# A change to a kernel

A Trainium2 kernel in raw Bass. Each change is traced through the code before it is run; then its result is given, and at the end why.

## The inputs

From the reference program:

~~~python
D_MODEL = 1024
BATCH = 1
SEQ = 512
DEPTH = 2
DEC_BATCH = 8
DEC_SEQ = 1
PAST_LEN = 2048
PAGE_SIZE = 128
N_META = 16
N_HEADS = 8
HEAD_DIM = 64
N_KV_HEADS = 4
GROUP = N_HEADS // N_KV_HEADS
ROT_DIM = HEAD_DIM // 4
ROPE_THETA = 500000.0
ATT_W = N_HEADS * HEAD_DIM
KV_W = N_KV_HEADS * HEAD_DIM
N_IDX_HEADS = 8
IDX_DIM = 64
IDX_ROT_DIM = IDX_DIM // 4
IDX_W_SCALE = (N_IDX_HEADS * IDX_DIM) ** -0.5
TOPK_MAX = 256
QBLOCK = 128
N_REC_HEADS = 4
REC_KEY_DIM = 128
REC_VAL_DIM = 128
REC_W = N_REC_HEADS * REC_KEY_DIM
REC_V = N_REC_HEADS * REC_VAL_DIM
REC_CHUNK = 64
D_FF = -(-8 * D_MODEL // (3 * 256)) * 256
EPS = 1e-6
SPLIT_SIZES = (ATT_W, KV_W, KV_W, N_IDX_HEADS * IDX_DIM, IDX_DIM, N_IDX_HEADS,
               REC_W, REC_W, REC_V, REC_V, D_MODEL, D_MODEL)
D_IN = sum(SPLIT_SIZES)
kernel_name = "meta_dsa_hgrn2_gated_hybrid_step"
_drawn_inputs = setup_inputs
def setup_inputs(seed: int = 0) -> dict:
    key = jax.random.key(seed)
    ks = jax.random.split(key, 24)
    f32 = jnp.float32
    n_pages = PAST_LEN // PAGE_SIZE
    n_pool = (DEC_BATCH * n_pages * 5) // 4
    def nrm(k, shape, scale):
        return jax.random.normal(k, shape, f32) * scale
    def gain(k, shape):
        return 1.0 + 0.01 * jax.random.normal(k, shape, f32)
    page_table = jax.random.permutation(ks[7], n_pool)[:DEC_BATCH * n_pages].reshape(DEC_BATCH, n_pages).astype(jnp.int32)
    return {
        "x_prompt": nrm(ks[0], (BATCH, SEQ, D_MODEL), 1.0),
        "x_sample": nrm(ks[1], (DEC_BATCH, DEC_SEQ, D_MODEL), 1.0),
        "cache_k": nrm(ks[2], (DEPTH, n_pool, PAGE_SIZE, N_KV_HEADS, HEAD_DIM), 1.0),
        "cache_v": nrm(ks[3], (DEPTH, n_pool, PAGE_SIZE, N_KV_HEADS, HEAD_DIM), 1.0),
        "cache_idx_k": nrm(ks[4], (DEPTH, n_pool, PAGE_SIZE, IDX_DIM), 1.0),
        "state_rec": nrm(ks[5], (DEPTH, DEC_BATCH, N_REC_HEADS, REC_KEY_DIM, REC_VAL_DIM), 0.5),
        "page_table": page_table,
        "meta_tokens": nrm(ks[6], (N_META, D_MODEL), 1.0),
        "w_in": nrm(ks[8], (DEPTH, D_MODEL, D_IN), D_MODEL ** -0.5),
        "norm_mix": gain(ks[9], (DEPTH, D_MODEL)),
        "q_norm": gain(ks[10], (DEPTH, HEAD_DIM)),
        "k_norm": gain(ks[11], (DEPTH, HEAD_DIM)),
        "lb_raw": nrm(ks[12], (DEPTH, REC_W), 0.1),
        "rec_norm": gain(ks[13], (DEPTH, REC_VAL_DIM)),
        "w_pa": nrm(ks[14], (DEPTH, ATT_W, D_MODEL), ATT_W ** -0.5),
        "w_pb": nrm(ks[15], (DEPTH, REC_V, D_MODEL), REC_V ** -0.5),
        "w_o": nrm(ks[16], (DEPTH, D_MODEL, D_MODEL), D_MODEL ** -0.5),
        "norm_ffn": gain(ks[17], (DEPTH, D_MODEL)),
        "w_gu": nrm(ks[18], (DEPTH, D_MODEL, 2 * D_FF), D_MODEL ** -0.5),
        "w_down": nrm(ks[19], (DEPTH, D_FF, D_MODEL), D_FF ** -0.5),
    }
def setup_inputs(seed=0):
    import zlib
    import numpy as np
    out = dict(_drawn_inputs(seed))
    spreads = {}
    factors = {'norm_mix': 4.014, 'q_norm': 8.0, 'k_norm': 5.218, 'rec_norm': 8.0, 'norm_ffn': 4.936}
    for name, (base, spread) in spreads.items():
        noise = np.random.default_rng([zlib.crc32(name.encode()), seed]).standard_normal(out[name].shape)
        drawn = base * np.exp(spread * noise) if base else spread * noise
        out[name] = __import__('jax').numpy.asarray(drawn.astype(out[name].dtype))
    for name, factor in factors.items():
        out[name] = (out[name] * factor).astype(out[name].dtype)
    return out
~~~

## The kernel

This version passes the check below. Parts that the changes do not touch are left out, as marked.

~~~python
def constants():
    import numpy as np
    P, T, TP = 128, 536, 528
    parts, where, at = [], {}, 0
    def add(name, a):
        nonlocal at
        full = np.zeros((P, a.shape[1]), np.float32)
        full[: a.shape[0]] = a
        where[name] = (at, a.shape[0], a.shape[1])
        parts.append(full)
        at += a.shape[1]
    i = np.arange(P)
# ... lines 13 to 54 left out
def build(nc, t, out):
# ... lines 56 to 60 left out
    ds = bass.ds
    P = 128
# ... lines 63 to 65 left out
    TP = NP + META
    T = TP + NB
    HT = T // 2
    KT = DM // P
    NPOOL, PAGE, PAGES, PAST = 160, 128, 16, 2048
    TOPK_P, TOPK_S = 128, 256
    EPS, NEG, PICKED = 1e-6, -1e30, -3e38
    IDX_SCALE = (8 * 64) ** -0.5
    ATT_SCALE = 64 ** -0.5
    TILES = [(128 * j, min(128, TP - 128 * j)) for j in range(5)]
    TILES_ALL = TILES[:4] + [(512, 24)]
    WIDTH = [128, 256, 384, 512, 528]
    SC_AT = [0, 0, 256, 640, 1152]
    HALVES = [64, 32, 16, 8, 4, 2, 1]
    A_TILES = [12, 8, 9, 10, 11, 4, 5, 6, 7, 0, 1, 2, 3]
    UA, UB, UM, UO = 0, 16, 32, 64
    HID = [12, 10]
    UG = [72, 112]
    UD = [96, 132]
    UNITS = 148
    OA, OB, OM, OO = 0, 14, 30, 62
    OG = [70, 102]
    OD = [94, 122]
    OUTS = 130
    items = ["norm1", ("rope", 12)]
# ... lines 91 to 99 left out
    items += [("key_turn", 0)]
    for r in range(8):
        if r < 7:
            items.append(("key_turn", r + 1))
        items.append(("key_dots", r))
    items += ["new_score"]
    items += [("dots", j, h) for j in range(1, 5) for h in range(8)]
# ... lines 107 to 113 stand in the diff
              ("sel_dots", 2), ("sel_dots", 3)]
    items += ["sel_rows", "sel_probs", "sel_pv", "sel_swap"]
    for lev in range(8):
        items += [("level", lev, 0), ("level", lev, 1)] + ([("level_tail", lev)] if lev >= 3 else [])
    items += [("v_turn", c) for c in range(5)] + ["v_sample", "k_sample"]
    for c in range(5):
        items += [("decayed", c), ("rec_out", c), ("state", c)]
# ... lines 121 to 130 left out
    with ctx:
        def sb(name, shape, dt=f32):
            return ctx.enter_context(nc.sbuf_tensor(name, shape, dt))
        def sem(name):
            return ctx.enter_context(nc.semaphore(name))
        x = sb("x", [P, KT, T])
        normed = sb("normed", [P, 2, KT, T], f32r)
        raw = [sb(f"raw{i}", [P, 8, P]) for i in range(4)]
        w_hi = [sb(f"w_hi{i}", [P, 8, P], f32r) for i in range(2)]
# ... lines 140 to 146 left out
        state = sb("state", [P, 4, P])
        last_decay = sb("last_decay", [P, 4, 5])
        pages_i = sb("pages_i", [P, 1], i32)
# ... lines 150 to 167 stand in the diff
        row_base = sb("row_base", [P, 1])
        s_tok = sb("s_tok", [NB, 328])
        w_tok = sb("w_tok", [P, 5, 8])
# ... lines 171 to 183 left out
        row_st = sb("row_st", [P, 2, 4])
# ... lines 185 to 193 left out
        TB = T * 4
# ... lines 195 to 203 left out
        sc = place("sc", [P, 1680], o); o_sc = o; o += 1680 * 4
# ... lines 205 to 219 left out
        E = place("E", [P, 2, TP], o_ss)
# ... lines 221 to 245 left out
        hidden = place("hidden", [P, 2, 12, T], 0, f32r)
        silu = place("silu", [P, T], 24 * TB)
        act_f = place("act_f", [P, T], 25 * TB)
# ... lines 249 to 251 left out
        acc = [ctx.enter_context(nc.psum_tensor(f"acc{i}", [P, 2, 512], f32)) for i in range(2)]
# ... lines 253 to 255 left out
        def halves(ap):
            return ap.rearrange("p (a b) -> p a b", a=2)
# ... lines 258 to 260 left out
        raw_ready = [sem(f"raw_ready{i}") for i in range(4)]
        hi_done, lo_done = sem("hi_done"), sem("lo_done")
        unit_done = sem("unit_done")
# ... lines 264 to 269 stand in the diff
            "page_rows_ready pages_gathered0 pages_gathered1 pages_used key_turned index_done dots_done topk sample_topk found_part bounds_exp x_turned "
            "weights_ready count_ready count_done list_part mask_counts page_counts slots_ready flag_ready "
            "masks_ready setup picks_ready rows_ready k_gathered v_gathered row_mask exps probs att_hi att_lo q_sel_ready "
# ... lines 273 to 275 left out
            "x_updated silu_done act_done hid_hi hid_lo layer_begun held y_ready y_stored0 y_stored1").split()}
# ... lines 277 to 279 left out
        def hold(eng):
            eng.sem_inc(S["held"], 1)
        def slot_of(item):
            return ITEM[item] % 2
        def wait_filled(eng, L, item):
            eng.wait_ge(filled[ITEM[item] % 2], L * (ITEMS // 2) + ITEM[item] // 2 + 1)
            return work[ITEM[item] % 2][:, :]
        def wait_drained(eng, L, item):
            eng.wait_ge(drained[ITEM[item] % 2], L * (ITEMS // 2) + ITEM[item] // 2 + 2)
# ... lines 289 to 299 left out
        def wait_unit(eng, L, u):
            eng.wait_ge(unit_done, L * UNITS + u + 3)
        def take(ins, o):
            ins.then_inc(taken[o % 2], 1)
        def store_state(sync, L, h):
            wait(sync, "s0_ready", L, 32, 8 * h + 8)
            sync.dma_start(out[9][ds(L, 1), :, h, :, :].rearrange("l b k v -> k (l b) v"), s0[:, h % 2, :, :])\
# ... lines 307 to 310 left out
        @block.sync
        def _(sync):
# ... lines 313 to 318 stand in the diff
                sync.sem_inc(taken[i], 1)
                sync.sem_inc(drained[i], 1)
# ... lines 321 to 339 left out
            with sync.Fori(0, DEPTH) as L:
                def load(u, q, slot, src, kt):
                    sync.wait_ge(hi_done, L * UNITS + u + 1)
                    sync.wait_ge(lo_done, L * UNITS + u + 1)
                    if isinstance(u, int):
                        hold(sync)
                    sync.dma_start(raw[slot][:, 0:kt, :], src).then_inc(raw_ready[slot], 16)
                def cols(w, col, lo=0, kt=KT):
                    return w[ds(L, 1), lo * P:(lo + kt) * P, ds(col, P)].rearrange("l (k p) n -> p (l k) n", p=P)
# ... lines 349 to 353 left out
                for n, tile in enumerate(A_TILES):
                    load(n, n // 4, n % 4, cols(t["w_in"], tile * P), KT)
                for n in range(13, 16):
                    sync.wait_ge(lo_done, L * UNITS + n + 1)
                    sync.sem_inc(raw_ready[n % 4], 16)
# ... lines 359 to 364 stand in the diff
                for dst, lo, n in ((kp, 0, 256), (vp, 256, 256), (kip, 512, 64)):
                    d = dst[ds(L, 1), 0, :, :].rearrange("l t c -> (l t) c")
# ... lines 367 to 369 left out
                for dst, lo, n in ((ksm, 0, 256), (vsm, 256, 256), (kism, 512, 64)):
                    sync.dma_start(dst[ds(L, 1), :, 0, :].rearrange("l b c -> (l b) c"), tok[16:24, 4, lo:lo + n])\
                        .then_inc(S["tok_stored"], 16)
                for h in range(4):
# ... lines 374 to 383 left out
                    if h == 0:
                        wait(sync, "state_ready", L, 20, 20)
                        sync.dma_start(out[5][ds(L, 1), 0, :, :, :].rearrange("l h k v -> k (l h) v"), state[:, :, :])\
                            .then_inc(S["state_stored"], 16)
                    if h >= 1:
# ... lines 389 to 399 stand in the diff
                for part in range(2):
                    n0 = 12 * part
                    with sync.Fori(0, HID[part] // 2) as g:
                        for i in range(4):
                            col = (i % 2) * DFF + (n0 + i // 2) * P
                            load(UG[part] + g * 4 + i, UG[part] // 4 + g, i, cols(t["w_gu"], g * 256 + col), KT)
                    kt = HID[part] // 2
# ... lines 407 to 425 left out
            sync.wait_ge(S["state_stored"], 16 * DEPTH + 16)
        @block.gpsimd
# ... lines 428 to 439 stand in the diff
                pool.wait_ge(S["page_rows_ready"], L * 8 + 8)
                pages = t["cache_idx_k"].rearrange("l g (q s) d -> (l g q) (s d)", q=4)
                def gather_pages(q):
                    if q >= 2:
                        wait(pool, "pages_used", L, 4, q - 1)
                    hold(pool)
                    pool.indirect_dma_start(idx_pages[:, q % 2, :], None, pages,
                                            bass.IndirectOffsetOnAxis(page_rows[:, q:q + 1].bitcast(u32), 0))\
                        .then_inc(S[f"pages_gathered{q % 2}"], 16)
# ... lines 449 to 466 stand in the diff
                    rows = src.rearrange("l g s n d -> (l g s) (n d)")
                    for i in range(16):
                        pool.indirect_dma_start(dst[:, i, :], None, rows,
                                                bass.IndirectOffsetOnAxis(row_idx[:, i:i + 1].bitcast(u32), 0))\
# ... lines 471 to 487 stand in the diff
            def transpose(dst, src):
                k = src.shape[0]
                return pe.transpose(dst, src, ident[0:k, 0:k])
# ... lines 491 to 499 left out
            with pe.Fori(0, DEPTH) as L:
                def begin(item):
                    pe.wait_ge(drained[slot_of(item)], L * (ITEMS // 2) + ITEM[item] // 2 + 1)
                    return work[slot_of(item)][:, :]
                def finish(mm, item):
                    mm.then_inc(filled[slot_of(item)], 1)
                def unit(u, s, kt, mov, k0, o, q, start=True, stop=True):
                    pe.wait_ge(lo_done, L * UNITS + u + 5)
                    if start:
                        pe.wait_ge(taken[o], L * (OUTS // 2) + q + 1)
# ... lines 510 to 517 left out
                    mm.then_inc(unit_done, 1)
# ... lines 519 to 536 left out
                pe.drain().then_inc(unit_done, 3)
                def rope_item(n):
# ... lines 539 to 541 left out
                    else:
                        pe.wait_ge(taken[0], L * (OUTS // 2) + 8)
                        pe.wait_ge(taken[1], L * (OUTS // 2) + 8)
# ... lines 545 to 632 left out
                mm = pe.matmul(ps[:, 0:1], C("page_before"), counts[:, 0:1], start=True, stop=True)
                finish(mm, "starts")
                with pe.Fori(0, 8) as g:
                    for i in range(2):
                        unit(UB + g * 2 + i, i, KT, normed, 0, i, OB // 2 + g)
# ... lines 638 to 644 stand in the diff
                    for c in range(0, WIDTH[j], 512):
# ... lines 646 to 652 stand in the diff
                    ps = begin(("turn", h, j))
                    wait(pe, "probs", L, 40, e + 1)
                    hold(pe)
                    for c in range(j + 1):
                        w = min(P, WIDTH[j] - c * P)
                        mm = transpose(ps[0:w, c * P:c * P + n], E[0:n, h % 2, c * P:c * P + w])
                    finish(mm, ("turn", h, j))
                def pv(n2, j):
                    r0, n = TILES[j]
                    ps = begin(("pv", n2, j))
                    for s in range(2):
                        h = 2 * n2 + s
                        wait_drained(pe, L, ("turn", h, j))
                        for c in range(j + 1):
                            w = min(P, WIDTH[j] - c * P)
# ... lines 668 to 677 stand in the diff
                    if n2 == 0:
                        ps = begin("new_flag")
                        wait(pe, "flag_ready", L, 1, 1)
                        mm = pe.matmul(ps[0:NB, 0:1], C("page_row"), unpicked[:, :], start=True, stop=True)
                        finish(mm, "new_flag")
# ... lines 683 to 834 left out
                for part in range(2):
# ... lines 836 to 838 left out
                    kt = HID[part] // 2
                    wait(pe, "hid_lo", L, 22, 12 if part == 0 else 22)
                    wait(pe, "hid_hi", L, 22, 12 if part == 0 else 22)
# ... lines 842 to 846 left out
                if ITEM.get("none") is not None:
                    pe.wait_ge(drained[1], L * (ITEMS // 2) + ITEMS // 2)
                    hold(pe)
                    pe.drain().then_inc(filled[1], 1)
# ... lines 851 to 857 left out
        def _(act):
# ... lines 859 to 867 left out
            with act.Fori(0, DEPTH) as L:
                so = Order(act, S["scalar_order"], L, SCA)
                def drain_to(dst, item, func=ACT.Copy, src=None, **kw):
                    ps = wait_filled(act, L, item)
                    act.activation(dst, ps if src is None else src, func, **kw).then_inc(drained[slot_of(item)], 1)
                def norm(item, w):
# ... lines 874 to 882 left out
                        act.activation(sq[:, k % 2, :], x[:, k, :], ACT.Square).then_inc(S["squares"], 1)
                    drain_to(halves(std[:, :]), item, ACT.Sqrt, pair(work[slot_of(item)]), scale=1.0 / DM, bias=eps[:, 0:1])
# ... lines 885 to 895 stand in the diff
                        act.wait_ge(taken[1], L * (OUTS // 2) + 8)
                    else:
# ... lines 898 to 903 left out
                for m, n in enumerate(order):
                    if m >= 1:
                        wait(act, "qk_normed", L, 6, m)
                    drain_to(halves(std[:, :]), ("sumsq", n), ACT.Sqrt, pair(work[slot_of(("sumsq", n))]),
# ... lines 908 to 915 left out
                drain_to(s_tok[:, :], "sample_tokens", src=work[slot_of("sample_tokens")][0:NB, 0:328])
                for j, (r0, n) in enumerate(TILES_ALL):
                    drain_to(tok[0:n, j, :], ("tokens", j), src=work[slot_of(("tokens", j))][0:n, 0:584])
                drain_to(swapped[:, :, :].rearrange("p a b -> p (a b)"), "swapped", src=work[slot_of("swapped")][:, 0:64])
                drain_to(new_tmp[:, :], "new_key_dots", ACT.Relu, work[slot_of("new_key_dots")][0:NB, 0:64])
# ... lines 921 to 928 left out
                key_turn(0)
                for r in range(8):
# ... lines 931 to 936 stand in the diff
                        m = (j - 1) * 8 + h
                        if m >= 2:
                            wait(act, "dots_done", L, 32, m - 1)
                        w = WIDTH[j]
                        drain_to(relu_buf(m, n, w), ("dots", j, h), ACT.Relu, work[slot_of(("dots", j, h))][0:n, 0:w])
                wait(act, "index_done", L, 9, 9)
# ... lines 943 to 948 stand in the diff
                    for j in range(5):
                        n, w = TILES[j][1], WIDTH[j]
                        for s in range(2):
                            e = n2 * 10 + j * 2 + s
                            wait(act, "row_mask", L, 40, e + 1)
                            act.activation(E[0:n, s, 0:w], E[0:n, s, 0:w], ACT.Exp, bias=row_st[0:n, s, 1:2],
                                           accum_out=row_st[0:n, s, 2:3]).then_inc(S["exps"], 1)
                        for s in range(2):
                            h = 2 * n2 + s
                            ps = wait_filled(act, L, ("turn", h, j))
                            if j < 4:
                                act.activation(pT[:, s, 0:j + 1, 0:n], ps[:, 0:(j + 1) * P].rearrange("p (c t) -> p c t", t=P),
                                               ACT.Copy).then_inc(drained[slot_of(("turn", h, j))], 1)
                            else:
                                so(act.activation(pT[:, s, 0:4, 0:n], ps[:, 0:512].rearrange("p (c t) -> p c t", t=P)[:, :, 0:n],
                                                  ACT.Copy))
                                act.activation(pT[0:16, s, 4, 0:n], ps[0:16, 512:512 + n], ACT.Copy)\
                                    .then_inc(drained[slot_of(("turn", h, j))], 1)
                        r0 = TILES[j][0]
                        drain_to(A[:, n2, r0:r0 + n], ("pv", n2, j), src=work[slot_of(("pv", n2, j))][:, 0:n])
# ... lines 969 to 977 left out
                for n in range(4):
                    wait(act, "att_ready", L, 4, 4)
                    act.wait_ge(S["tok_stored"], L * 144 + 144)
                    act.activation(att_hl[:, 0, n, :], A[:, n, :], ACT.Copy).then_inc(S["att_hi"], 1)
# ... lines 982 to 988 left out
                for c in range(5):
                    n = TILES[c][1]
                    drain_to(v_tok[0:n, c, :], ("v_turn", c), src=work[slot_of(("v_turn", c))][0:n, 0:512])
                drain_to(v_s[:, :], "v_sample", src=work[slot_of("v_sample")][0:NB, 0:512])
                drain_to(k_s[:, :], "k_sample", src=work[slot_of("k_sample")][0:NB, 0:512])
# ... lines 994 to 1005 left out
                for c, (r0, n) in enumerate(TILES):
                    if c >= 2:
                        wait_filled(act, L, ("state", c - 2))
                    drain_to(decayed[0:n, c % 2, :], ("decayed", c), src=work[slot_of(("decayed", c))][0:n, 0:512])
                    ps = work[slot_of(("rec_out", c))][:, 0:512].rearrange("p (h t) -> p h t", t=P)[:, :, 0:n]
                    drain_to(B[:, 8:12, r0:r0 + n], ("rec_out", c), src=ps)
                for h in range(4):
                    drain_to(B[:, 8 + h, TP:T], ("rec_sample", h), src=work[slot_of(("rec_sample", h))][:, 0:NB])
# ... lines 1014 to 1022 left out
                for h in range(4):
                    if h >= 1:
                        wait(act, "rec_f", L, 4, h)
                    drain_to(halves(std[:, :]), ("rec_sumsq", h), ACT.Sqrt, pair(work[slot_of(("rec_sumsq", h))]),
# ... lines 1027 to 1029 left out
                for h in range(4):
                    wait(act, "rec_f", L, 4, 4)
                    act.activation(rec_hl[:, 0, h, :], B[:, 8 + h, :], ACT.Copy).then_inc(S["rec_hi"], 1)
                wait(act, "rec_lo", L, 4, 4)
# ... lines 1034 to 1052 stand in the diff
                act.wait_ge(filled[j % 2], DEPTH * (ITEMS // 2) + j // 2 + 1)
                if j >= 2:
                    act.wait_ge(S[f"y_stored{j % 2}"], 16 * (j // 2))
                else:
                    act.wait_ge(unit_done, DEPTH * UNITS + 2)
                act.activation(y_rows[0:n, j % 2, :], work[j % 2][0:n, :], ACT.Copy).then_inc(S["y_ready"], 1)
                act.wait_ge(S["y_ready"], j + 1)
                act.sem_inc(drained[j % 2], 1)
# ... lines 1061 to 1066 stand in the diff
            vec.memset(row_base[:, :], 0.0)
            vec.wait_ge(S["loads_ready"], 304)
            vec.tensor_copy(level_mask[:, :, :], level_f[:, :, :])
            vec.tensor_copy(pages_f[:, :], pages_i[:, :]).then_inc(S["par_ready"], 1)
            vec.wait_ge(S["par_ready"], 1)
            TS(page_base[:, :], pages_f[:, :], float(PAGE), 1.0, ALU.mult, ALU.add).then_inc(S["masks_ready"], 1)
# ... lines 1073 to 1078 left out
            vec.drain().then_inc(S["masks_ready"], 1)
# ... lines 1080 to 1092 left out
            TS(params[:, :, 23:27], params[:, :, 19:23], -1.0, 1.0, ALU.mult, ALU.add).then_inc(S["setup"], 1)
            vec.wait_ge(S["setup"], 14)
            vec.wait_ge(S["par_ready"], 1)
            TS(page_rows_f[:, :], C("iota")[:, 0:4], 0.0, None, ALU.mult).then_inc(S["setup"], 1)
            vec.wait_ge(S["setup"], 15)
            for q in range(4):
                TS(page_rows_f[:, q:q + 1], pages_f[:, :], 4.0, float(q), ALU.mult, ALU.add).then_inc(S["setup"], 1)
            vec.wait_ge(S["setup"], 19)
            vec.wait_ge(S["x_ready"], KT)
            with vec.Fori(0, DEPTH) as L:
                vo = Order(vec, S["vector_order"], L, VEC)
                def drain_ins(ins, item):
                    ins.then_inc(drained[slot_of(item)], 1)
# ... lines 1106 to 1112 left out
                vec.drain().then_inc(S["layer_begun"], 1)
                vo.settle()
                def norm(item, w):
# ... lines 1116 to 1118 left out
                    def rest(k):
                        wait(vec, "normed_hi", L, NORMS * KT, w * KT + k + 1)
                        TT(normed[:, 1, k, :], tmp[:, k % 2, :], normed[:, 0, k, :].bitcast(f32), ALU.subtract)\
                            .then_inc(S["normed_lo"], 1)
# ... lines 1123 to 1131 left out
                def rope_tile(n, m):
                    ps = wait_filled(vec, L, ("rope", n))
                    rows = 64 if n == 12 else P
                    drain_ins(TT(halves(tmp[0:rows, m % 2, :]), pair(ps)[0:rows], halves(rope[0:rows, 1, :]), ALU.mult),
# ... lines 1136 to 1160 left out
                for p0 in (0, 64):
                    dst = q_idx[p0:p0 + 64, p0:p0 + 64].rearrange("p (b i s) -> p b i s", i=4, s=2)
                    s = p0 // 64
                    vec.tensor_copy(dst[:, :, :, s], qi[p0:p0 + 64]).then_inc(S["weights_ready"], 1)
                    vec.tensor_copy(dst[:, :, :, 1 - s], sw[p0:p0 + 64]).then_inc(S["weights_ready"], 1)
                ps = wait_filled(vec, L, "index_weights")
                drain_ins(STT(w_page[:, :, :], ps[:, 0:8].unsqueeze(1).broadcast_to((P, 8, 8)), IDX_SCALE,
# ... lines 1168 to 1197 left out
                for r in range(8):
# ... lines 1199 to 1206 left out
                    if r % 2 == 1 and r < 7:
                        vec.drain().then_inc(S["pages_used"], 1)
                vec.drain().then_inc(S["pages_used"], 1)
                ps = wait_filled(vec, L, "new_score")
                drain_ins(TT(sc_page[:, P:P + 1], ps[:, 0:1], C("not_last"), ALU.add), "new_score")
# ... lines 1212 to 1215 left out
                def count_trial():
# ... lines 1217 to 1219 left out
                    vec.tensor_reduce(counts[:, 0:1], above[:, :], AX.X, ALU.add).then_inc(S["count_ready"], 1)
# ... lines 1221 to 1230 left out
                for j in range(1, 5):
                    n, w = TILES[j][1], WIDTH[j]
                    dst = sc[0:n, SC_AT[j]:SC_AT[j] + w]
# ... lines 1234 to 1255 left out
                vec.tensor_reduce(counts[:, 0:1], above[:, :], AX.X, ALU.add).then_inc(S["mask_counts"], 1)
                vec.tensor_reduce(counts[:, 1:2], equal[:, :], AX.X, ALU.add).then_inc(S["mask_counts"], 1)
# ... lines 1258 to 1265 left out
                drain_ins(TT(ties_left[:, :], ties_left[:, :], ps[:, 3:4], ALU.subtract), "ties")
# ... lines 1267 to 1271 left out
                vec.tensor_reduce(counts[:, 0:1], above[:, :], AX.X, ALU.add).then_inc(S["mask_counts"], 1)
# ... lines 1273 to 1275 left out
                TS(unpicked[:, :], unpicked[:, :], NEG, None, ALU.mult).then_inc(S["flag_ready"], 1)
                hold(vec)
                with vec.Fori(0, 17) as r:
                    vec.max(top8[:, :], code[:, :]).then_inc(S["list_part"], 1)
                    vec.wait_ge(S["list_part"], L * 51 + r * 3 + 1)
                    hold(vec)
                    vec.tensor_copy(lists[:, ds(r * 8, 8)], top8[:, :]).then_inc(S["list_part"], 1)
                    vec.match_replace(code[:, :], top8[:, :], code[:, :], -1.0).then_inc(S["list_part"], 1)
# ... lines 1284 to 1287 left out
                drain_ins(vec.tensor_copy(lists[:, 136:137], ps[:, 0:1]), "starts")
# ... lines 1289 to 1295 left out
                vo(STT(slot_o[:, :, :], slot_d[:, :, :], counts[:, 0:1], slot_o[:, :, :], ALU.is_lt, ALU.mult))
                vo.settle()
                wait_drained(vec, L, "starts")
                for half in range(2):
# ... lines 1300 to 1316 stand in the diff
                    for r in range(4):
                        ps = wait_filled(vec, L, ("slots", r))
                        got = ps[:, :].rearrange("p (k c) -> p k c", k=2)[:, :, 0:274].rearrange("p k (g c) -> p k g c", c=137)
                        rel = slot_l[:, :].rearrange("p (k g) -> p k g", k=2)
                        vo(TS(rel, got[:, :, :, 136], -1.0, C("row_number")[:, r // 2:r // 2 + 1], ALU.mult, ALU.add))
# ... lines 1322 to 1325 left out
                        drain_ins(TT(slot_x[:, :, :, :], slot_x[:, :, :, :], got[:, :, :, 0:136], ALU.mult), ("slots", r))
# ... lines 1327 to 1336 left out
                    TS(row_base[:, :], row_base[:, :], float(NPOOL * PAGE), None, ALU.add).then_inc(S["rows_ready"], 1)
                    vec.drain().then_inc(S["rows_ready"], 1)
                for n2 in range(4):
                    for j in range(5):
                        n, w = TILES[j][1], WIDTH[j]
                        mask = sc[0:n, SC_AT[j]:SC_AT[j] + w] if j else C("causal")
# ... lines 1343 to 1357 stand in the diff
                            wait(vec, "exps", L, 40, e + 1)
                            vo(vec.reciprocal(row_st[0:n, s, 3:4], row_st[0:n, s, 2:3]))
                            vo.settle()
                            TS(E[0:n, s, 0:w], E[0:n, s, 0:w], row_st[0:n, s, 3:4], None, ALU.mult).then_inc(S["probs"], 1)
                    if n2 == 0:
                        pick_rows()
                for r in range(4):
                    ps = wait_filled(vec, L, ("sel_dots", r))
                    dst = sel_s[:, :, :].rearrange("p a (b c) -> p (a b) c", c=8)[:, 4 * r:4 * r + 4, :]
                    drain_ins(TT(dst, ps[:, 0:32].rearrange("p (a c) -> p a c", c=8),
# ... lines 1368 to 1372 left out
                vec.drain().then_inc(S["sel_scores"], 1)
# ... lines 1374 to 1376 left out
                drain_ins(vec.tensor_copy(sel_p[:, 0:256], ps[0:64, 0:256]), "sel_rows")
# ... lines 1378 to 1385 left out
                TS(sel_c[:, 1:2], sel_c[:, 0:1], -ATT_SCALE, None, ALU.mult).then_inc(S["sel_exp"], 1)
# ... lines 1387 to 1391 left out
                TS(sel_new[:, :], C("head_row"), sel_p[:, 256:257], None, ALU.mult).then_inc(S["sel_probs_ready"], 1)
                vec.drain().then_inc(S["sel_probs_ready"], 1)
                ps = wait_filled(vec, L, "sel_probs")
                vo(vec.tensor_copy(sel_pT[:, 0:128], ps[:, 0:128]))
                drain_ins(vec.tensor_copy(sel_pT[0:NB, 128:192], ps[0:NB, 128:192]), "sel_probs")
                ps = wait_filled(vec, L, "sel_pv")
                drain_ins(vec.tensor_copy(sel_o[:, :, :, :].rearrange("p a b c -> p (a b c)"), ps[:, 0:64]), "sel_pv")
# ... lines 1399 to 1405 left out
                vec.drain().then_inc(drained[slot_of("sel_swap")], 1)
# ... lines 1407 to 1412 left out
                for h in range(4):
# ... lines 1414 to 1416 left out
                    TS(K[:, h, :], B[:, 4 + h, :], -1.0, 1.0, ALU.mult, ALU.add).then_inc(S["forget"], 1)
# ... lines 1418 to 1429 left out
                def level_scores(lev):
                    for hp in range(2):
                        ps = wait_filled(vec, L, ("level", lev, hp))
                        hold(vec)
                        drain_ins(vec.copy_predicated(
# ... lines 1435 to 1437 left out
                    if lev >= 3:
                        ps = wait_filled(vec, L, ("level_tail", lev))
                        hold(vec)
                        drain_ins(vec.copy_predicated(Atail[:, :, :], level_mask[0:16, lev:lev + 1, 0:16].broadcast_to((16, 4, 16)),
# ... lines 1442 to 1463 left out
                for c in range(5):
# ... lines 1465 to 1470 left out
                    vec.drain().then_inc(drained[slot_of(("state", c))], 1)
                wait_drained(vec, L, "v_sample")
                for h in range(4):
# ... lines 1474 to 1483 left out
                    vec.drain().then_inc(drained[slot_of(("rank1", h))], 1)
# ... lines 1485 to 1495 left out
                with vec.Fori(0, KT) as g:
                    wait_unit(vec, L, UM + g * 4 + 2)
                    vec.wait_ge(taken[0], L * (OUTS // 2) + OM // 2 + g * 2 + 2)
                    TT(halves(mix[:, 0, :]), acc[0][:, :, 0:HT], halves(gate_s[:, 0, :]), ALU.mult).then_inc(taken[0], 1)
                    wait_unit(vec, L, UM + g * 4 + 3)
                    vec.wait_ge(taken[1], L * (OUTS // 2) + OM // 2 + g * 2 + 2)
                    TT(halves(mix[:, 1, :]), acc[1][:, :, 0:HT], halves(gate_s[:, 1, :]), ALU.mult).then_inc(taken[1], 1)
                    vec.wait_ge(taken[0], L * (OUTS // 2) + OM // 2 + g * 2 + 3)
                    vec.wait_ge(taken[1], L * (OUTS // 2) + OM // 2 + g * 2 + 3)
# ... lines 1505 to 1511 left out
                with vec.Fori(0, 4) as g:
                    for i in range(2):
                        wait_unit(vec, L, UO + g * 2 + i)
                        xk = x[:, ds(g * 2 + i, 1), :].rearrange("p a (b c) -> p (a b) c", b=2)
                        TT(xk, acc[i][:, :, 0:HT], xk, ALU.add).then_inc(taken[i], 1)
                        vec.drain().then_inc(S["x_updated"], 1)
                norm("norm2", 1)
                for part in range(2):
                    with vec.Fori(0, HID[part]) as g:
                        wait_unit(vec, L, UG[part] + g * 2 + 1)
                        vec.wait_ge(taken[0], L * (OUTS // 2) + OG[part] // 2 + g + 2)
# ... lines 1523 to 1570 left out
~~~

## The check

Each version is built for the chip and then run in the instruction-level simulator with its race detector on. The run must end, and the outputs must be finite and agree with the reference within bounds. A version can fail by a data race, a semaphore race, a deadlock, NaN or inf, wrong values, a read of memory that it has not written, or a refusal by the build. The simulator fills memory that was never written with NaN and refuses most reads of bytes that still belong to an earlier tile.

## Change 1, to the kernel above

~~~diff
--- before.py
+++ after.py
@@ -107,7 +107,7 @@
     items += ["ties", "starts"]
     for n in range(4):
         for j in range(5):
-            items += [("qk", 2 * n, j), ("qk", 2 * n + 1, j), ("turn", 2 * n, j), ("turn", 2 * n + 1, j), ("pv", n, j)]
+            items += [("turn", 2 * n, j), ("turn", 2 * n + 1, j), ("pv", n, j)]
         if n == 0:
             items += ["new_flag"] + [("slots", r) for r in range(4)]
     items += [("sel_turn", 0), ("sel_turn", 1), ("sel_dots", 0), ("sel_turn", 2), ("sel_dots", 1), ("sel_turn", 3),
@@ -150,18 +150,18 @@
         pages_f = sb("pages_f", [P, 1])
         page_rows = sb("page_rows", [P, 4], i32)
         page_rows_f = sb("page_rows_f", [P, 4])
-        page_base = sb("page_base", [P, 1])
-        top8 = sb("top8", [P, 8])
+        pick_cols = sb("pick_cols", [P, 8])
+        page_base = pick_cols[:, 0:1]
+        top8_pair = sb("top8_pair", [P, 2, 8])
+        top8, top8b = top8_pair[:, 0, :], top8_pair[:, 1, :]
         limit = sb("limit", [P, 1], u32)
         trial = sb("trial", [P, 1], u32)
         enough = sb("enough", [P, 1], u8)
-        counts = sb("counts", [P, 2])
-        first_slot = sb("first_slot", [P, 1])
-        ties_left = sb("ties_left", [P, 1])
-        unpicked = sb("unpicked", [P, 1])
+        counts = pick_cols[:, 1:3]
+        first_slot, ties_left, unpicked = (pick_cols[:, i:i + 1] for i in (3, 4, 5))
         new_score = sb("new_score", [NB, 1])
-        slot_l = sb("slot_l", [P, 4])
-        picks = sb("picks", [P, 16])
+        picks = sb("picks", [P, 20])
+        slot_l, picks = picks[:, 16:20], picks[:, 0:16]
         row_idx = sb("row_idx", [P, 16], i32)
         new_mask = sb("new_mask", [P, 16])
         flag = sb("flag", [NB, 1])
@@ -264,6 +264,8 @@
         taken = [sem(f"taken{i}") for i in range(2)]
         filled = [sem(f"filled{i}") for i in range(2)]
         drained = [sem(f"drained{i}") for i in range(2)]
+        qk_filled = [sem(f"qk_filled{i}") for i in range(2)]
+        qk_drained = [sem(f"qk_drained{i}") for i in range(2)]
         S = {n: sem(n) for n in (
             "vector_order scalar_order gpsimd_order loads_ready x_landed x_ready par_ready squares squares_used "
             "normed_f normed_hi normed_lo qk_squares qk_normed roped dup_landed ki_dup_landed rope_landed "
@@ -313,6 +315,8 @@
             sync.sem_inc(hi_done, 4)
             sync.sem_inc(lo_done, 4)
             sync.sem_inc(unit_done, 2)
+            for i in range(2):
+                sync.sem_inc(qk_drained[i], 1)
             sync.sem_inc(S["x_updated"], 1)
             sync.sem_inc(S["state_stored"], 16)
             for i in range(2):
@@ -359,6 +363,12 @@
                 with sync.Fori(0, 4) as g:
                     for i in range(4):
                         load(UB + g * 4 + i, UB // 4 + g, i, cols(t["w_in"], 1608 + g * 512 + i * P), KT)
+                def load_merge(g):
+                    load(UM + g * 4, UM // 4 + g, 0, cols(t["w_in"], 3656 + g * P), KT)
+                    load(UM + g * 4 + 1, UM // 4 + g, 1, cols(t["w_in"], 4680 + g * P), KT)
+                    load(UM + g * 4 + 2, UM // 4 + g, 2, cols(t["w_pa"], g * P, 0, 4), 4)
+                    load(UM + g * 4 + 3, UM // 4 + g, 3, cols(t["w_pb"], g * P, 0, 4), 4)
+                load_merge(0)
                 wait_drained(sync, L, ("tokens", 4))
                 wait_drained(sync, L, ("tokens", 3))
                 kp, vp, kip, ksm, vsm, kism = out[2], out[3], out[4], out[6], out[7], out[8]
@@ -389,11 +399,8 @@
                         store_state(sync, L, h - 1)
                 store_state(sync, L, 3)
                 hold(sync)
-                with sync.Fori(0, KT) as g:
-                    load(UM + g * 4, UM // 4 + g, 0, cols(t["w_in"], 3656 + g * P), KT)
-                    load(UM + g * 4 + 1, UM // 4 + g, 1, cols(t["w_in"], 4680 + g * P), KT)
-                    load(UM + g * 4 + 2, UM // 4 + g, 2, cols(t["w_pa"], g * P, 0, 4), 4)
-                    load(UM + g * 4 + 3, UM // 4 + g, 3, cols(t["w_pb"], g * P, 0, 4), 4)
+                with sync.Fori(1, KT) as g:
+                    load_merge(g)
                 with sync.Fori(0, 2) as g:
                     for i in range(4):
                         load(UO + g * 4 + i, UO // 4 + g, i, cols(t["w_o"], g * 512 + i * P), KT)
@@ -428,12 +435,8 @@
         def _(pool):
             pool.wait_ge(S["par_ready"], 1)
             with pool.Fori(0, DEPTH) as L:
-                def split(u, q, slot, kt):
+                def rest(u, slot, kt):
                     s = slot % 2
-                    pool.wait_ge(raw_ready[slot], L * (UNITS // 4 * 16) + q * 16 + 16)
-                    pool.wait_ge(unit_done, L * UNITS + u + 1)
-                    hold(pool)
-                    pool.tensor_copy(w_hi[s][:, 0:kt, :], raw[slot][:, 0:kt, :]).then_inc(hi_done, 1)
                     pool.wait_ge(hi_done, L * UNITS + u + 5)
                     pool.tensor_tensor(w_lo[s][:, 0:kt, :], raw[slot][:, 0:kt, :], w_hi[s][:, 0:kt, :].bitcast(f32),
                                        ALU.subtract).then_inc(lo_done, 1)
@@ -449,18 +452,17 @@
                 gather_pages(0)
                 gather_pages(1)
                 for n in range(13):
-                    split(n, n // 4, n % 4, KT)
+                    rest(n, n % 4, KT)
                 pool.wait_ge(raw_ready[1], L * (UNITS // 4 * 16) + 3 * 16 + 16)
                 pool.wait_ge(raw_ready[2], L * (UNITS // 4 * 16) + 3 * 16 + 16)
                 pool.wait_ge(raw_ready[3], L * (UNITS // 4 * 16) + 3 * 16 + 16)
                 hold(pool)
-                pool.drain().then_inc(hi_done, 3)
                 pool.drain().then_inc(lo_done, 3)
                 gather_pages(2)
                 gather_pages(3)
                 with pool.Fori(0, 4) as g:
                     for i in range(4):
-                        split(UB + g * 4 + i, UB // 4 + g, i, KT)
+                        rest(UB + g * 4 + i, i, KT)
                 wait(pool, "rows_ready", L, 2, 1)
                 hold(pool)
                 for src, dst, done in ((t["cache_k"], k_sel, "k_gathered"), (t["cache_v"], v_sel, "v_gathered")):
@@ -471,17 +473,17 @@
                             .then_inc(S[done], 16)
                 with pool.Fori(0, KT) as g:
                     for i in range(4):
-                        split(UM + g * 4 + i, UM // 4 + g, i, KT if i < 2 else 4)
+                        rest(UM + g * 4 + i, i, KT if i < 2 else 4)
                 with pool.Fori(0, 2) as g:
                     for i in range(4):
-                        split(UO + g * 4 + i, UO // 4 + g, i, KT)
+                        rest(UO + g * 4 + i, i, KT)
                 for part in range(2):
                     with pool.Fori(0, HID[part] // 2) as g:
                         for i in range(4):
-                            split(UG[part] + g * 4 + i, UG[part] // 4 + g, i, KT)
+                            rest(UG[part] + g * 4 + i, i, KT)
                     with pool.Fori(0, 4) as g:
                         for i in range(4):
-                            split(UD[part] + g * 4 + i, UD[part] // 4 + g, i, HID[part] // 2)
+                            rest(UD[part] + g * 4 + i, i, HID[part] // 2)
         @block.tensor
         def _(pe):
             ident = C("ident")
@@ -638,7 +640,9 @@
                 pe.wait_ge(S["dup_landed"], L * 64 + 64)
                 def qk(h, j):
                     r0, n = TILES[j]
-                    ps = begin(("qk", h, j))
+                    s, step = h % 2, (h // 2) * 5 + j
+                    ps = acc[s][:, :, :].rearrange("p a b -> p (a b)")
+                    pe.wait_ge(qk_drained[s], L * 20 + step + 1)
                     hold(pe)
                     kv, p0 = h // 2, 64 * (h % 2)
                     key = A[p0:p0 + 64, 4 + kv // 2, :] if 64 * (kv % 2) == p0 else k_dup[p0:p0 + 64, kv // 2, :]
@@ -646,7 +650,7 @@
                         w = min(512, WIDTH[j] - c)
                         mm = pe.matmul(ps[0:n, c:c + w], A[p0:p0 + 64, h // 2, r0:r0 + n], key[:, c:c + w],
                                        start=True, stop=True)
-                    finish(mm, ("qk", h, j))
+                    mm.then_inc(qk_filled[s], 1)
                 def turn(h, j):
                     r0, n = TILES[j]
                     e = (h // 2) * 10 + j * 2 + h % 2
@@ -668,10 +672,17 @@
                             mm = pe.matmul(ps[64 * s:64 * s + 64, 0:n], tok[0:w, c, 256 + n2 * 64:320 + n2 * 64],
                                            pT[0:w, s, c, 0:n], start=c == 0, stop=c == j)
                     finish(mm, ("pv", n2, j))
+                pe.wait_ge(taken[0], L * (OUTS // 2) + OM // 2 + 1)
+                pe.wait_ge(taken[1], L * (OUTS // 2) + OM // 2 + 1)
+                hold(pe)
+                qk(0, 0)
+                qk(1, 0)
                 for n2 in range(4):
                     for j in range(5):
-                        qk(2 * n2, j)
-                        qk(2 * n2 + 1, j)
+                        if n2 * 5 + j < 19:
+                            nn, nj = (n2, j + 1) if j < 4 else (n2 + 1, 0)
+                            qk(2 * nn, nj)
+                            qk(2 * nn + 1, nj)
                         turn(2 * n2, j)
                         turn(2 * n2 + 1, j)
                         pv(n2, j)
@@ -885,11 +896,20 @@
                     for k in range(KT):
                         wait(act, "normed_f", L, NORMS * KT, w * KT + k + 1)
                         act.activation(normed[:, 0, k, :], tmp[:, k % 2, :], ACT.Copy).then_inc(S["normed_hi"], 1)
+                def split(u, slot, q, kt=KT):
+                    act.wait_ge(raw_ready[slot], L * (UNITS // 4 * 16) + q * 16 + 16)
+                    act.wait_ge(unit_done, L * UNITS + u + 1)
+                    act.activation(w_hi[slot % 2][:, 0:kt, :], raw[slot][:, 0:kt, :], ACT.Copy).then_inc(hi_done, 1)
+                split(0, 0, 0)
+                split(1, 1, 0)
                 norm("norm1", 0)
                 for n, tile in enumerate(A_TILES):
+                    if n < 11:
+                        split(n + 2, (n + 2) % 4, (n + 2) // 4)
                     wait_unit(act, L, n)
                     take(act.activation(halves(A[:, tile, :]), acc[n % 2][:, :, 0:HT], ACT.Copy), n)
                 act.drain().then_inc(taken[1], 1)
+                act.drain().then_inc(hi_done, 3)
                 def qk_square(m):
                     if m == 0:
                         act.wait_ge(taken[0], L * (OUTS // 2) + 8)
@@ -931,6 +951,8 @@
                     if r < 7:
                         key_turn(r + 1)
                     key_dots(r)
+                split(UB, 0, UB // 4)
+                split(UB + 1, 1, UB // 4)
                 for j in range(1, 5):
                     n = TILES[j][1]
                     for h in range(8):
@@ -943,6 +965,7 @@
                 for kind, func in enumerate((ACT.Silu, ACT.Sigmoid, ACT.Copy, ACT.Silu)):
                     for i in range(4):
                         n = kind * 4 + i
+                        split(UB + n + 2, (n + 2) % 4, (UB + n + 2) // 4)
                         wait_unit(act, L, UB + n)
                         take(act.activation(halves(B[:, n, :]), acc[n % 2][:, :, 0:HT], func), OB + n)
                 for n2 in range(4):
@@ -1034,19 +1057,34 @@
                 act.wait_ge(S["s0_stored"], L * 64 + 64)
                 with act.Fori(0, KT) as g:
                     for i in range(2):
+                        split(UM + g * 4 + i + 2, i + 2, UM // 4 + g, 4)
                         wait_unit(act, L, UM + g * 4 + i)
                         act.activation(halves(gate_s[:, i, :]), acc[i][:, :, 0:HT], ACT.Sigmoid).then_inc(taken[i], 1)
+                    for i in range(2):
+                        split(UM + g * 4 + i + 4, i, UM // 4 + g + 1)
                     act.wait_ge(S["mixed"], L * 8 + g + 1)
                     act.activation(merged[:, 0, ds(g, 1), :].rearrange("p a t -> p (a t)"), mix[:, 0, :], ACT.Copy)\
                         .then_inc(S["merged_hi"], 1)
+                with act.Fori(0, 2) as g:
+                    for i in range(4):
+                        split(UO + g * 4 + i + 2, (i + 2) % 4, UO // 4 + g + (i + 2) // 4)
                 norm("norm2", 1)
                 for part in range(2):
-                    with act.Fori(0, HID[part]) as g:
-                        wait_unit(act, L, UG[part] + g * 2)
-                        act.activation(halves(silu[:, :]), acc[0][:, :, 0:HT], ACT.Silu).then_inc(taken[0], 1)
-                        act.wait_ge(S["act_done"], L * 22 + 12 * part + g + 1)
-                        act.activation(hidden[:, 0, ds(g, 1), :].rearrange("p a t -> p (a t)"), act_f[:, :], ACT.Copy)\
-                            .then_inc(S["hid_hi"], 1)
+                    with act.Fori(0, HID[part] // 2) as g:
+                        for e in range(2):
+                            i = 2 * e
+                            split(UG[part] + g * 4 + i + 2, (i + 2) % 4, UG[part] // 4 + g + (i + 2) // 4)
+                            wait_unit(act, L, UG[part] + g * 4 + i)
+                            act.activation(halves(silu[:, :]), acc[0][:, :, 0:HT], ACT.Silu).then_inc(taken[0], 1)
+                            split(UG[part] + g * 4 + i + 3, (i + 3) % 4, UG[part] // 4 + g + (i + 3) // 4)
+                            act.wait_ge(S["act_done"], L * 22 + 12 * part + g * 2 + e + 1)
+                            act.activation(hidden[:, 0, ds(g * 2 + e, 1), :].rearrange("p a t -> p (a t)"), act_f[:, :],
+                                           ACT.Copy).then_inc(S["hid_hi"], 1)
+                    with act.Fori(0, 4 - part) as g:
+                        for i in range(4):
+                            split(UD[part] + g * 4 + i + 2, (i + 2) % 4, UD[part] // 4 + g + (i + 2) // 4)
+                split(UNITS - 2, 2, UNITS // 4 - 1)
+                split(UNITS - 1, 3, UNITS // 4 - 1)
                 so.end()
                 act.wait_ge(S["act_done"], L * 22 + 22)
             for j, (r0, n) in enumerate(TILES_ALL):
@@ -1061,6 +1099,7 @@
         @block.vector
         def _(vec):
             TT, TS, STT = vec.tensor_tensor, vec.tensor_scalar, vec.scalar_tensor_tensor
+            vec.sem_inc(S["topk"], 1)
             vec.memset(eps[:, :], EPS).then_inc(S["setup"], 1)
             vec.memset(q_idx[:, :], 0.0).then_inc(S["setup"], 1)
             vec.memset(q_sel[:, :, :, :], 0.0).then_inc(S["setup"], 1)
@@ -1300,17 +1339,29 @@
                     TT(slot_b[:, :, half, :], slot_o[:, half:half + 1, :].broadcast_to((P, NB, P)),
                        C("page_row").unsqueeze(2).broadcast_to((P, NB, P)), ALU.mult).then_inc(S["slots_ready"], 1)
                 hold(vec)
-                for j in range(1, 5):
-                    n, w = TILES[j][1], WIDTH[j]
-                    dst = sc[0:n, SC_AT[j]:SC_AT[j] + w]
+                def score_tile(j):
+                    return sc[0:TILES[j][1], SC_AT[j]:SC_AT[j] + WIDTH[j]]
+                for pair_no in range(2):
+                    d0, d1 = score_tile(2 * pair_no + 1), score_tile(2 * pair_no + 2)
+                    t0, t1 = top8[:, :], top8b[0:TILES[2 * pair_no + 2][1], :]
                     with vec.Fori(0, TOPK_P // 8) as r:
-                        vec.max(top8[0:n, :], dst).then_inc(S["topk"], 1)
-                        vec.wait_ge(S["topk"], (L * 4 + (j - 1)) * (TOPK_P // 4) + r * 2 + 1)
+                        seen = L * (TOPK_P // 8 * 8) + pair_no * (TOPK_P // 8 * 4) + r * 4 + 1
+                        vec.max(t0, d0).then_inc(S["topk"], 1)
+                        vec.wait_ge(S["topk"], seen)
                         hold(vec)
-                        vec.match_replace(dst, top8[0:n, :], dst, PICKED).then_inc(S["topk"], 1)
-                        vec.wait_ge(S["topk"], (L * 4 + (j - 1)) * (TOPK_P // 4) + r * 2 + 2)
+                        vec.max(t1, d1).then_inc(S["topk"], 1)
+                        vec.wait_ge(S["topk"], seen + 1)
                         hold(vec)
-                    vo(TS(dst, dst, PICKED, NEG, ALU.is_gt, ALU.mult))
+                        vec.match_replace(d0, t0, d0, PICKED).then_inc(S["topk"], 1)
+                        vec.wait_ge(S["topk"], seen + 2)
+                        hold(vec)
+                        vec.match_replace(d1, t1, d1, PICKED).then_inc(S["topk"], 1)
+                        vec.wait_ge(S["topk"], seen + 3)
+                        hold(vec)
+                    vec.wait_ge(S["topk"], L * (TOPK_P // 8 * 8) + (pair_no + 1) * (TOPK_P // 8 * 4) + 1)
+                    hold(vec)
+                    vo(TS(d0, d0, PICKED, NEG, ALU.is_gt, ALU.mult))
+                    vo(TS(d1, d1, PICKED, NEG, ALU.is_gt, ALU.mult))
                 def pick_rows():
                     ps = wait_filled(vec, L, "new_flag")
                     drain_ins(vec.tensor_copy(flag[:, :], ps[0:NB, 0:1]), "new_flag")
@@ -1343,15 +1394,15 @@
                         for s in range(2):
                             h = 2 * n2 + s
                             e = n2 * 10 + j * 2 + s
-                            ps = wait_filled(vec, L, ("qk", h, j))
+                            vec.wait_ge(qk_filled[s], L * 20 + n2 * 5 + j + 1)
+                            ps = acc[s][:, :, :].rearrange("p a b -> p (a b)")
                             if e >= 2:
                                 pj, pn = (j - 1, n2) if j else (4, n2 - 1)
-                                if slot_of(("turn", 2 * pn + s, pj)) != slot_of(("qk", h, j)):
-                                    wait_filled(vec, L, ("turn", 2 * pn + s, pj))
+                                wait_filled(vec, L, ("turn", 2 * pn + s, pj))
                             hold(vec)
-                            drain_ins(vec.tensor_tensor_reduce(E[0:n, s, 0:w], ps[0:n, 0:w], mask, ATT_SCALE, -3e38,
-                                                               ALU.add, ALU.max, row_st[0:n, s, 0:1]), ("qk", h, j))
-                            wait_drained(vec, L, ("qk", h, j))
+                            vec.tensor_tensor_reduce(E[0:n, s, 0:w], ps[0:n, 0:w], mask, ATT_SCALE, -3e38,
+                                                     ALU.add, ALU.max, row_st[0:n, s, 0:1]).then_inc(qk_drained[s], 1)
+                            vec.wait_ge(qk_drained[s], L * 20 + n2 * 5 + j + 2)
                             TS(row_st[0:n, s, 1:2], row_st[0:n, s, 0:1], -1.0, None, ALU.mult).then_inc(S["row_mask"], 1)
                         for s in range(2):
                             e = n2 * 10 + j * 2 + s
~~~

### Trace

1. Hunks in order.
- `items` loses 40 `qk` entries, 10 per n.
- `page_base`, `counts`, `first_slot`, `ties_left` and `unpicked` become columns of `pick_cols`. `slot_l` becomes columns 16:20 of a 20-wide `picks`. `top8`/`top8b` are the halves of `top8_pair`.
- New semaphores `qk_filled[2]` and `qk_drained[2]`; sync seeds the latter with 1.
- sync: `load_merge(0)` moves ahead of the token stores; the later loop is `Fori(1, KT)`.
- Pool: `split` becomes `rest` (low part only), and the `hi_done` +3 goes.
- PE: `qk` writes `acc[s]`, one step ahead, after waits on `taken`.
- ACT: takes over `w_hi` and `hi_done`; the UG loop is halved with an inner e.
- Vector: `topk` seeded with 1, top-k run on tile pairs, and the score read comes from `acc[s]`.

2. Small tensors. `pick_cols` is 8 wide: page_base 0, counts 1:3, then 3, 4, 5. Nothing overlaps. The right side of `slot_l, picks = picks[:, 16:20], picks[:, 0:16]` is evaluated first, giving 4 and 16 columns. All are fp32 at 4-byte multiples, legal starts under the Trainium skill's SBUF page. Further uses such as `counts[:, 0:1]` slice an AP again, which is valid. The space change is tens of bytes.

3. Item parity. Each n now has 15 items instead of 25; both are odd, so items after each n keep their parity. The total drops by 40, so `ITEMS // 2` drops by 20 on both slots. PE order turn, turn, pv, then new_flag after n 0, matches the list. Closed.

4. Unit counters for the split on ACT. `hi_done` starts at 4. `split(u)` waits `unit_done >= L*148+u+1`; with the seed of 2 that means unit u-2 is done, so `w_hi[u%2]` is free. `rest(u)` waits `hi_done >= L*148+u+5`, meaning the high part of u is done. Has Pool lost its guards on `raw` and `w_lo`? ACT waited for `raw_ready` and `unit_done` before that increment, so both orders carry over. The reload waits on `hi_done` and `lo_done` at u+1, that is u-4 read by both engines.

5. Units 13 to 15. After unit 12, `hi_done` is 17 and the ACT drain makes it 20. sync raises `raw_ready[1..3]` to 64, needing only `lo_done` 14 to 16. Pool then adds 3 to `lo_done`. Load 17 needs `hi_done >= 18` and `lo_done >= 18`, both met. PE's drain takes `unit_done` from 15 to 18, so `split(16)` (17) and `split(17)` (18) pass. `raw_ready[0]` is 64+16=80 = 4*16+16. Pool performs gathers 2 and 3 before `rest(UB)`, so key_turn/key_dots on ACT are not blocked by the new splits, which follow them.

6. ACT coverage of units.
- Before norm1: 0, 1. The A loop with n<11: 2 to 12.
- Before dots: 16, 17. The B loop: 18 to 33. At n=14 this is unit 32, slot 0, q 32//4=8; `raw_ready[0]` must be 144, and 128 plus `load_merge(0)` gives it.
- UM loop: g=0 gives 34, 35 (kt 4), 36, 37; g=7 gives 62, 63, 64, 65, with q for 64 being 8+8=16.
- UO loop: 66 to 73; the last has q 16+1+1=18=73//4.
- UG0: 74 to 97. UD0, four trips: 98 to 113. UG1: 114 to 133. UD1, `4 - part`=3 trips: 134 to 145. Then 146, 147 in slots 2, 3 with q 36.
That is 145 splits plus the drain's 3 = 148 per layer. Every unit once, in order.

7. Do UD splits with the default `KT` read unwritten bytes? Loads fill 6 or 5 of 8 k-tiles, but every raw slot was filled to 8 in the A phase. The rest is old, written, ordered data. The excess in `w_hi` is not read when Pool's low part and PE use kt. Closed.

8. Can ACT deadlock? At A, `split(n+2)` needs unit n, which needs the output from n-2 to be taken; ACT took it two trips earlier. At UM, unit +2 needs `taken[0]` from the gate activation, which precedes the split of +4. Unit +3 likewise, and Vector frees both. At UO, outputs are taken by Vector and `merged_hi` for g=7 is already incremented. At UG, the split of i+3 waits for unit i+1, whose `acc[1]` Vector freed in the previous trip. `act_done` is waited for at `g*2+e+1`, matching the old count. UD needs `hid_hi` 12 or 22, all issued earlier. In layer 1, `split(1)` waits 150, the last unit of layer 0, which nothing later on ACT feeds.

9. sync's early `load_merge(0)`: load 35 waits 36, the low part of unit 31. That needs PE's unit 29 and ACT's B loop; neither has a printed wait on the token stores, which ACT wants only before `att_hl`. The earlier code already blocked there on unit 27. No cycle.

10. `acc` handover. PE waits `taken >= L*65+16`: 1+7+8 = 16 on each side, all A and B outputs taken. `acc[s]` flattened is 1024 columns; the 528-wide tile is 512 in one bank and 16 in the next, each matmul within a bank. At step k, PE waits `qk_drained[s] >= 20L+k+1`: 1 at k=0; at 7, Vector's read of step 6; at 19, 20. Vector waits `qk_filled >= 20L+k+1`, reads, then waits for 20L+k+2. Counts agree and no bank is written while read. Before unit UM writes acc, `turn(7,4)` waited for `probs` 40, which Vector incremented after all acc reads.

11. Pipeline cycle? PE at step k issues qk(k+1), needing Vector's read of k. That read needs turn(k-1), issued earlier on PE. After step 4, new_flag and slots come before PE needs step 5's read, so `pick_rows` can finish. E is overwritten only after the now unconditional `wait_filled` on the turn of the same s one step earlier. `pT` is rewritten after ACT drained the earlier pv. ACT's pv drain into `A[:, n2, r0:r0+n]` overwrites queries of step k, already read; qk(k+1) reads another tile or another n2. Closed.

12. Top-k chain, first trip of layer 0: seed 1; max t0 makes 2; wait 1; max t1 makes 3; wait 2 (t0 valid); replace d0 makes 4; wait 3 (t1 valid); replace d1 makes 5; wait 4 (d0 replaced). Next trip: max t0 reads d0 safely, wait 5, max t1 reads replaced d1. Last trip r=15: waits 61 to 64, then 65 covers all. Pair 1 begins at 65, layer 1 at 129=128+1. Tile 4 has 16 partitions and t1 is cut to 16. The `vo` calls are still four per layer, so `VEC` holds.

13. Could one wait be met by different increments? `hi_done` in the loop comes only from ACT, `qk_filled` from PE, `topk` from Vector. Those queues are stated strict FIFO for ScalarE and VectorE, and matmuls complete in program order. The sync seed of `qk_drained` is waited for by PE before Vector's first increment.

14. No fault found. The riskiest new access is PE's early write of `acc[s]`, closed by `pe.wait_ge(qk_drained[s], L * 20 + step + 1)` together with the `taken` waits. The rest risk lies in omitted lines that might use `raw`, `w_hi` or a renamed tensor in another way. The forecast is a pass.

Verdict before the run: it passes the check (chance of passing: 82 in 100).

### Result

The version passed the check.

## Why change 1 passed

A near version deadlocked:

~~~text
DeadlockException: Deadlock detected!
simulate(): machine quiescent with 5 timeline(s) still parked — deadlock:
  Core 0: ACT waits for SP, SP waits for PE, PE waits for ACT.
  The program has branches, so an instruction said to be still to come may never run.
  Core 0: ACT is stuck at I-5612 (RegisterAlu, just before kernel.py:899): raw_ready0 (Sem100) is 128 and must be >= 144. SP I-160 (DMACopy, kernel.py:350) adds 16 on each pass of its loop, and SP is stuck in that loop at I-9794; 10 more instructions would add to it.
[cut]
~~~

From that version to this one:

~~~diff
--- before.py
+++ after.py
@@ -364,4 +364,10 @@
                     for i in range(4):
                         load(UB + g * 4 + i, UB // 4 + g, i, cols(t["w_in"], 1608 + g * 512 + i * P), KT)
+                def load_merge(g):
+                    load(UM + g * 4, UM // 4 + g, 0, cols(t["w_in"], 3656 + g * P), KT)
+                    load(UM + g * 4 + 1, UM // 4 + g, 1, cols(t["w_in"], 4680 + g * P), KT)
+                    load(UM + g * 4 + 2, UM // 4 + g, 2, cols(t["w_pa"], g * P, 0, 4), 4)
+                    load(UM + g * 4 + 3, UM // 4 + g, 3, cols(t["w_pb"], g * P, 0, 4), 4)
+                load_merge(0)
                 wait_drained(sync, L, ("tokens", 4))
                 wait_drained(sync, L, ("tokens", 3))
@@ -394,9 +400,6 @@
                 store_state(sync, L, 3)
                 hold(sync)
-                with sync.Fori(0, KT) as g:
-                    load(UM + g * 4, UM // 4 + g, 0, cols(t["w_in"], 3656 + g * P), KT)
-                    load(UM + g * 4 + 1, UM // 4 + g, 1, cols(t["w_in"], 4680 + g * P), KT)
-                    load(UM + g * 4 + 2, UM // 4 + g, 2, cols(t["w_pa"], g * P, 0, 4), 4)
-                    load(UM + g * 4 + 3, UM // 4 + g, 3, cols(t["w_pb"], g * P, 0, 4), 4)
+                with sync.Fori(1, KT) as g:
+                    load_merge(g)
                 with sync.Fori(0, 2) as g:
                     for i in range(4):
~~~

ACT now makes the high parts and runs them two units ahead. In its B loop at n = 14, `split(UB + n + 2, ...)` is unit 32, the first merge unit. In layer 0 it waits for `raw_ready[0]` at 8·16 + 16 = 144. The A and B loads fill slot 0 eight times (units 0, 4, 8, 12, 16, 20, 24, 28), which gives only 128.

The ninth fill is the first load of `load_merge(0)`. It now stands right after the B loads, before SP's token and state stores. Those loads need only units 28 to 31 split, which ACT reaches without them.

In the near version all merge loads stood after `store_state(sync, L, 3)`. Its message shows ACT with `raw_ready0` at 128, needing 144, and the cycle ACT, SP, PE. SP was likely at `wait_filled(sync, L, ("decayed", 4))`, ahead of its state stores, which needs PE's later work. PE was likely at the new `pe.wait_ge(taken[0], L * (OUTS // 2) + OM // 2 + 1)`. That wait needs 16, while the seed and the outputs taken before n = 14 give 15. The message names neither of those two lines.

The rule comes from the code and the message: an in-order engine must not wait for a load whose issue depends on that engine's own later work.

The trace in hindsight. The forecast was right. Step 6 decided it: "`raw_ready[0]` must be 144, and 128 plus `load_merge(0)` gives it" is exactly the pair of numbers in the near version's message. Step 9 closed the other side: the early loads wait only up to the low part of unit 31, and no printed wait ties that to the token stores. The closing step named the early write of `acc[s]` as the riskiest access; its reasons hold, but the near version broke at the load order. Step 9 leaned on printed waits only, and step 14 left a doubt about omitted uses of `raw` and `w_hi`; the pass settles both for the simulator. A run on the chip: not run.

To carry over. When a split or prefetch is moved to an engine that runs some units ahead, find the first unit it takes from the next phase. Then check that the loading queue issues that unit's load before any wait that depends on the engine's later work.
